# A change to a kernel

A Trainium2 kernel in raw Bass. Each change is traced through the code before it is run; then its result is given, and at the end why.

## The inputs

From the reference program:

~~~python
D_MODEL = 1024
BATCH = 1
SEQ = 512
DEPTH = 1
N_MIXERS = 2
N_ATTN_LAYERS = (DEPTH + N_MIXERS - 1) // N_MIXERS
N_FOURIER_LAYERS = DEPTH // N_MIXERS
N_DIFF_HEADS = 8
DIFF_HEAD_DIM = D_MODEL // N_DIFF_HEADS // 2
DIFF_V_DIM = 2 * DIFF_HEAD_DIM
Q_BLOCK = 128
N_FOURIER_GROUPS = 4
FOURIER_GROUP_DIM = D_MODEL // N_FOURIER_GROUPS
N_EXPERT_GROUPS = 4
EXPERTS_PER_GROUP = 4
N_EXPERTS = N_EXPERT_GROUPS * EXPERTS_PER_GROUP
EXPERT_TOP_K = 2
D_EXPERT = D_MODEL // 2
N_ADA = 6
ADA_INIT_SCALE = 0.5
EPS = 1e-6
DEPTH_2 = 2
N_ATTN_HEADS = 8
HEAD_DIM = D_MODEL // 16
ATTN_DIM = N_ATTN_HEADS * HEAD_DIM
FORGET_BIAS_MEAN = 3.0
POOL_WINDOWS = (2, 4, 8, 16)
N_POOL_GROUPS = len(POOL_WINDOWS)
POOL_GROUP_DIM = D_MODEL // 8
POOL_DIM = N_POOL_GROUPS * POOL_GROUP_DIM
EVEN_IN_DIM = 3 * ATTN_DIM + N_ATTN_HEADS + POOL_DIM
EVEN_MIX_DIM = ATTN_DIM + POOL_DIM
CONV_DIM = D_MODEL
CONV_WIDTH = 31
D_FF = 2816
FFN_CONV_WIDTH = 3
N_EVEN = (DEPTH_2 + 1) // 2
def setup_inputs(seed=0):
    out = dict(first_inputs(seed))
    for name, value in second_inputs(seed + 1).items():
        if name != "x":
            out[name + "_2"] = value
    return out
def setup_inputs(seed=0):
    import zlib
    import numpy as np
    out = dict(_drawn_inputs(seed))
    spreads = {}
    factors = {'norm_mix': 5.969,
     'norm_ffn': 4.306,
     'attn_lam_q1': 200.0,
     'attn_lam_k1': 53.16,
     'attn_lam_q2': 8.0,
     'attn_lam_k2': 8.0,
     'attn_subln': 6.316,
     'router_group_b': 8.0,
     'router_expert_b': 8.0,
     'even_q_norm_g_2': 6.118,
     'even_k_norm_g_2': 4.964,
     'odd_dw_b_2': 3.254,
     'odd_ln_b_2': 6.627,
     'ffn_conv_b_2': 3.172}
    for name, (base, spread) in spreads.items():
        noise = np.random.default_rng([zlib.crc32(name.encode()), seed]).standard_normal(out[name].shape)
        drawn = base * np.exp(spread * noise) if base else spread * noise
        out[name] = __import__('jax').numpy.asarray(drawn.astype(out[name].dtype))
    for name, factor in factors.items():
        out[name] = (out[name] * factor).astype(out[name].dtype)
    return out
~~~

## The kernel

This version passes the check below. Parts that the changes do not touch are left out, as marked.

~~~python
from contextlib import ExitStack
import concourse.bass as bass
from concourse import mybir
F32 = mybir.dt.float32
F32R = mybir.dt.float32r
I32 = mybir.dt.int32
U32 = mybir.dt.uint32
ALU = mybir.AluOpType
ACT = mybir.ActivationFunctionType
AX = mybir.AxisListType
P = 128
T = 512
NT = T // P
D = 1024
KC = D // P
H = 8
DH = 64
NE = 16
NG = 4
# ... lines 20 to 22 left out
FC = FF // P
WIN = (2, 4, 8, 16)
TAPS = 31
SLOTS = 4
AHEAD = 2
# ... lines 28 to 36 left out
POOL_TAPS = 9
# ... lines 38 to 40 left out
class Cols:
    def __init__(self, widths):
        self.at, self.n = {}, 0
        for name, w in widths:
            self.at[name] = (self.n, w)
            self.n += w
    def __getitem__(self, name):
# ... lines 48 to 54 stand in the diff
              ("q_norm", 1), ("k_norm", 1), ("pool_scale", NG), ("odd_norm", KC), ("dw_b", KC),
              ("ln_g", KC), ("ln_b", KC), ("dw_w", KC * TAPS), ("ffn_norm", 2 * KC),
              ("ffn_w", 2 * FC * 2 * 3), ("ffn_b", 2 * FC * 2)])
class Stream:
    def __init__(self, sem, name, src, raw, hi, lo):
# ... lines 60 to 63 left out
        self.used = sem(f"{name}_used")
# ... lines 65 to 70 left out
    def split_hi(self, act, i, c):
        s = c % SLOTS
        act.wait_ge(self.loaded[s], i * 16 + 16 * (c // SLOTS + 1))
        act.wait_ge(self.used, i * SLOTS + (c + 1))
        act.activation(self.hi[:, s, :], self.raw[:, s, :], ACT.Copy).then_inc(self.hi_done, 1)
    def split_lo(self, dve, i, c):
        s = c % SLOTS
        dve.wait_ge(self.hi_done, i * SLOTS + (c + 1))
        dve.tensor_tensor(self.lo[:, s, :], self.raw[:, s, :], self.hi[:, s, :].bitcast(F32),
                          ALU.subtract).then_inc(self.lo_done, 1)
    def ready(self, pe, i, c):
        pe.wait_ge(self.lo_done, i * SLOTS + (SLOTS + c + 1))
    def multiplied(self, eng, i, c):
        eng.wait_ge(self.used, i * SLOTS + (SLOTS + c + 1))
    def parts(self, c, k, n=P):
        s = c % SLOTS
        return self.hi[:, s, k * n:(k + 1) * n], self.lo[:, s, k * n:(k + 1) * n]
class ExpertStream:
    def __init__(self, sem, src, ring, hi, lo, loaded):
# ... lines 90 to 93 left out
        self.used = sem("m_used")
    def load(self, sp, base, i, c):
        sp.wait_ge(self.lo_done, base + (c + 1))
        sp.dma_start(self.ring[:, c], self.src[bass.ds(i, 1), c]).then_inc(self.loaded[c][0], 16)
    def split_hi(self, act, base, lap, c):
        loaded, before = self.loaded[c % RING]
        act.wait_ge(loaded, lap * 16 + (before + 16 * (c // RING + 1)))
        act.wait_ge(self.used, base + (c + 1))
        act.activation(self.hi[c % PARTS_M], self.ring[:, c % RING], ACT.Copy).then_inc(self.hi_done, 1)
    def split_lo(self, dve, base, c):
        dve.wait_ge(self.hi_done, base + (c + 1))
        dve.tensor_tensor(self.lo[c % PARTS_M], self.ring[:, c % RING], self.hi[c % PARTS_M].bitcast(F32),
                          ALU.subtract).then_inc(self.lo_done, 1)
    def ready(self, pe, base, c):
        pe.wait_ge(self.lo_done, base + (RING + c + 1))
    def multiplied(self, eng, base, c):
        eng.wait_ge(self.used, base + (PARTS_M + c + 1))
    def parts(self, c, k, n):
        return self.hi[c % PARTS_M][:, k * n:(k + 1) * n], self.lo[c % PARTS_M][:, k * n:(k + 1) * n]
def build(nc, a, out):
    ctx = ExitStack()
    with ctx:
        def sb(name, shape, dt=F32, stack=ctx):
            return stack.enter_context(nc.sbuf_tensor(name, shape, dt))
        def sem(name):
            return ctx.enter_context(nc.semaphore(name))
        const = sb("const", [P, CONST.n])
        param = sb("param", [P, PARAM.n])
        x = sb("x", [P, KC, T])
        with ExitStack() as st:
            h_hi = sb("h_hi", [P, KC, T], F32R, stack=st)
            h_lo = sb("h_lo", [P, KC, T], F32R, stack=st)
# ... lines 126 to 131 stand in the diff
        mod = sb("mod", [P, 6 * KC])
        scale1 = sb("scale1", [P, KC])
        scale2 = sb("scale2", [P, KC])
        cond = sb("cond", [P, KC])
        gain_e = sb("gain_e", [P, KC])
        scrap = sb("scrap", [P, 1])
        at_p = tmp
# ... lines 139 to 153 left out
        lam_prod = sb("lam_prod", [P, 2])
        lam_exp = sb("lam_exp", [P, 2])
        neg_lam = sb("neg_lam", [P, 2])
        subln = sb("subln", [P, 1])
        o_ssq = sb("o_ssq", [P, NT, H])
        o_std = sb("o_std", [P, NT, H])
# ... lines 160 to 177 stand in the diff
                qk_sq = sb("qk_sq", [P, KC, T], stack=st2)
            c_rows = sb("c_rows", [P, H, T], stack=st)
            v2 = sb("v2", [P, NT, T], stack=st)
            u2 = sb("u2", [P, NG, 16 + T], stack=st)
# ... lines 182 to 209 left out
        with ExitStack() as st:
# ... lines 211 to 235 left out
            m_lo = sb("m_lo", [P, PARTS_M - SLOTS, 1024], F32R, stack=st)
            e_x = [e_x0, sb("e_x1", [P, D], stack=st)]
            e_y = [e_y0, sb("e_y1", [P, D], stack=st)]
        h_dram = nc.dram_tensor("h_dram", (T, D), F32, kind="Internal").ap()
# ... lines 240 to 245 stand in the diff
        def PR(name, i=0, w=None):
            s = PARAM[name]
            return param[:, s] if w is None else param[:, s.start + i:s.start + i + w]
        def PR_at(name, i, per=1, off=0):
            s = PARAM[name]
            at = i * per + (s.start + off)
            return param[:, at:at + 1] if isinstance(i, int) else param[:, bass.ds(at, 1)]
        sa = Stream(sem, "a", a["w_a"], raw, w_hi, w_lo)
# ... lines 254 to 257 left out
        in_ada = [sem(f"in_ada{q}") for q in range(4)]
        fetched = [sem(f"fetched{s}") for s in range(2)]
# ... lines 260 to 264 left out
        ada_step, mod_cols, mod_done = sems("ada_step mod_cols mod_done")
        adb_step = sem("adb_step")
# ... lines 267 to 269 left out
        acc_free, v_out = sems("acc_free v_out")
        lam_step, lam_mm, lam_e = sems("lam_step lam_mm lam_e")
        hd_ready, s_ready, s_free, nm_ready, exp_ready = sems("hd_ready s_ready s_free nm_ready exp_ready")
        r_ready, c_ready, a1_ready, a_ready = sems("r_ready c_ready a1_ready a_ready")
        tr_ready, pt_ready, o_ready, o_copied, o_squared = sems("tr_ready pt_ready o_ready o_copied o_squared")
# ... lines 275 to 300 left out
        def _(sp):
            sp.dma_start(const[:], a["const"]).then_inc(in_const, 16)
# ... lines 303 to 305 left out
            for q in range(4):
                sp.dma_start(ada[:, q], a["ada_a"][q]).then_inc(in_ada[q], 16)
# ... lines 308 to 334 left out
        def _(act):
            norm = [0]
            def rms_square(n, j, k, ready=None, src=x, sem=x_new):
                if ready is not None:
                    act.wait_ge(sem, ready + j + 1)
# ... lines 340 to 343 left out
            def two_squares(ready):
                for j, k in enumerate(LAST_FIRST):
                    if j == KC - 2:
                        sqrt_table()
                    act.wait_ge(x_new, ready + j + 1)
                    for half in range(2):
                        act.wait_ge(sq_free, KC * 2 + 2 * j + half + 1)
                        act.activation(tmp[:, (2 * j + half) % 4], x[:, k], ACT.Square,
                                       scale=PR("norm_final", k, 1) if half else 1.0).then_inc(sq_done, 1)
            def sqrt_table():
                act.activation(scrap[:], C("one"), ACT.Sqrt)
            def rms_squares(n, ready=None, src=x, order=range(KC), sem=x_new):
                for j, k in enumerate(order):
                    rms_square(n, j, k, ready, src, sem)
# ... lines 358 to 363 left out
            def rms_std(n):
                act.wait_ge(sq_free, 4 + KC * (n + 1))
                act.activation(std, ps[:, SSQ, 0:P], ACT.Sqrt, bias=C("eps"), scale=1.0 / D).then_inc(std_done, 1)
            def hi_parts(at, bias=None):
                for k in range(KC):
                    act.wait_ge(t_done, at + k + 1)
                    if bias is None:
                        ins = act.activation(h_hi[:, k], tmp[:, k % 4], ACT.Copy)
                    else:
                        ins = act.activation(h_hi[:, k], tmp[:, k % 4], ACT.Identity, bias=bias(k))
                    ins.then_inc(hhi_done, 1)
            act.wait_ge(in_const, 48)
            act.activation(cond[:], PR("c"), ACT.Silu).then_inc(cond_done, 1)
            act.wait_ge(in_x, 16)
            rms_squares(0)
# ... lines 379 to 401 stand in the diff
                    act.activation(at_p[:, t % 2 * 2 + half], at_p[:, t % 2 * 2 + half], ACT.Exp,
                                   bias=at_nm[:, t % 2, half:half + 1],
                                   accum_out=at_sum[:, t % 2, half:half + 1]).then_inc(exp_ready, 1)
            def evict_turned(i, t):
                act.wait_ge(tr_ready, i * 8 + (2 + t + 1))
                act.wait_ge(o_ready, i * 8 + (t + 1))
                act.activation(at_pt[:, t % 2], ps[:, 4 + t % 2].rearrange("p (k c) -> p k c", k=NT), ACT.Copy)\
                   .then_inc(pt_ready, 1)
            def squares_of_o(i, t):
                act.wait_ge(o_copied, i * 8 + (2 + t + 1))
                act.wait_ge(o_squared, i * 8 + (t + 1))
                act.activation(junk[:, t % 2], o[:, t % NT, bass.ds((i * 2 + t // NT) * P, P)], ACT.Square,
# ... lines 414 to 424 stand in the diff
            exps(0, 1)
            evict_turned(0, 0)
            with act.Fori(0, H // 2 - 1) as i:
# ... lines 428 to 430 left out
            act.activation(o_std[:], o_ssq[:], ACT.Sqrt, bias=C("eps"), scale=1.0 / P).then_inc(o_std_done, 1)
            for k in range(KC):
                act.wait_ge(o_tr, k + 1)
                act.activation(h_hi[:, k], ps[:, k % 4], ACT.Copy, scale=subln[:, 0:1]).then_inc(hhi_done, 1)
# ... lines 435 to 443 left out
            act.activation(r44[:, 1], r44[:, 0], ACT.Exp).then_inc(route_exp, 1)
            act.wait_ge(route_sel, 2)
            act.activation(r4[:, 9], r4[:, 8], ACT.Exp).then_inc(route_exp, 1)
            act.sem_inc(silu_done, 1)
            act.sem_inc(y_evicted, 1)
            act.wait_ge(rounds_done, 1)
            n_rounds = act.value_load(rounds[0:1, 0:1], min_val=1, max_val=NT)
            def expert_tokens_hi(n):
                act.wait_ge(e_turned, n + 3)
                act.activation(e_hi[:].rearrange("p (b k) c -> p b (k c)", b=2), ps[:, 0:2], ACT.Copy).then_inc(e_hi_done, 1)
# ... lines 454 to 457 left out
            def hidden_hi(n):
                act.wait_ge(hid_turned, n + 2)
                act.activation(hid_hi[:].rearrange("p f c -> p (f c)"), ps[:, 4], ACT.Copy).then_inc(hid_hi_done, 1)
            def evict_y(base, c, n, s):
                sm.multiplied(act, base, c)
                act.wait_ge(y_free, n + 1)
                act.activation(e_y[s][:].rearrange("p (b c) -> p b c", b=2), ps[:, 5:7], ACT.Copy).then_inc(y_evicted, 1)
# ... lines 465 to 496 left out
            act.activation(std, ps[:, SSQ, 0:P], ACT.Sqrt, bias=C("eps"), scale=1.0 / D).then_inc(std_done, 1)
            act.wait_ge(rms_step, 2)
            act.activation(std, rms_t[:, 1], ACT.Sqrt, bias=C("eps")).then_inc(std_done, 1)
            act.sem_inc(q2_done, 2)
            act.wait_ge(w2_in, 32)
            act.activation(wf_hi[:], w_f[:], ACT.Copy).then_inc(wf_hi_done, 1)
# ... lines 503 to 505 left out
            with act.Fori(0, 2) as i:
                for c in range(SLOTS):
                    sb_.split_hi(act, i, c + AHEAD)
                    sb_.multiplied(act, i, c)
                    act.activation(k2[:, bass.ds(i * SLOTS + c, 1)], ps[:, c % 2:c % 2 + 1], ACT.Copy).then_inc(q2_done, 1)
# ... lines 511 to 580 left out
            def ffn_act(f, n, t_at, i0, c0):
                rms_std(n)
                hi_parts(t_at)
                with act.Fori(0, 2 * FC // SLOTS) as it:
                    for c in range(SLOTS):
# ... lines 586 to 589 left out
                        act.activation(tmp[:, c], ps[:, c], ACT.Identity,
                                       scale=PR_at("ffn_w", it, 6, 3 * p + (f * 2 + val) * 3 * FC + 2),
                                       bias=PR_at("ffn_b", it, 2, p + (f * 2 + val) * FC)).then_inc(tap0, 1)
                        if val:
# ... lines 594 to 596 left out
                            act.activation(gv_hi[:, bass.ds(it * 2 + p, 1)], tmp[:, c:c + 1], ACT.Copy).then_inc(ghi_done, 1)
# ... lines 598 to 608 left out
            with act.Fori(0, KC // 2) as it:
                for c in range(SLOTS):
                    sb_.split_hi(act, it + 22, 2 + c + AHEAD)
                    if c % 2:
# ... lines 613 to 617 left out
                        for j in range(PE_TAPS):
                            act.activation(diag[:, p, j], C("ident"), ACT.Copy,
                                           scale=PR_at("dw_w", it, 2 * TAPS, p * TAPS + POOL_TAPS + j))\
                               .then_inc(diag_done, 1)
                        act.wait_ge(glu_done, it * 2 + (2 + p + 1))
                        act.activation(part[:, p], glu[:, p, 0:T], ACT.Copy,
                                       scale=PR_at("dw_w", it, 2 * TAPS, p * TAPS)).then_inc(prod_done, 1)
                        for j in range(1, POOL_TAPS):
                            n = p * (POOL_TAPS - 1) + j - 1
                            act.wait_ge(part_step, it * (2 * POOL_TAPS - 2) + (n + 1))
                            act.activation(prod[:, n % 4], glu[:, p, j:j + T], ACT.Copy,
                                           scale=PR_at("dw_w", it, 2 * TAPS, p * TAPS + j)).then_inc(prod_done, 1)
            rms_squares(7, ready=0, src=conv, sem=centred)
            rms_std(7)
            for k in range(KC):
                act.wait_ge(t_done, 5 * KC + k + 1)
                act.activation(act_out[:, k], tmp[:, k % 4], ACT.Silu, bias=PR("ln_b", k, 1)).then_inc(ln_silu, 1)
                act.wait_ge(ln_silu, k + 1)
                act.activation(h_hi[:, k], act_out[:, k], ACT.Copy).then_inc(hhi_done, 1)
# ... lines 637 to 639 left out
        def _(pe):
# ... lines 641 to 648 left out
            def spread(rows, bank):
                for t in range(NT):
                    last = pe.matmul(ps[:, bank, t * P:(t + 1) * P], C("pick", t * P, P), rows, start=True, stop=True,
                                     skip_group_check=True)
# ... lines 653 to 658 left out
            def parts_made(k, at):
                pe.wait_ge(hlo_done, at + k + 1)
            def product(dst, w, k, first, last, src_hi=None, src_lo=None):
                hi, lo = w
                a_hi = h_hi[:, k] if src_hi is None else src_hi
                a_lo = h_lo[:, k] if src_lo is None else src_lo
                pe.matmul(dst, hi, a_hi, start=first, stop=False, skip_group_check=True)
                pe.matmul(dst, hi, a_lo, start=False, stop=False, skip_group_check=True)
                return pe.matmul(dst, lo, a_hi, start=False, stop=last, skip_group_check=True)
            def product_t(dst, w, k, t, first, last):
                hi, lo = w
                tok = slice(t * P, (t + 1) * P)
                pe.matmul(dst, h_hi[:, k, tok], hi, start=first, stop=False, skip_group_check=True)
                pe.matmul(dst, h_lo[:, k, tok], hi, start=False, stop=False, skip_group_check=True)
                return pe.matmul(dst, h_hi[:, k, tok], lo, start=False, stop=last, skip_group_check=True)
            pe.sem_inc(sa.used, SLOTS)
            pe.sem_inc(sq_free, 4)
            pe.wait_ge(ones_done, 1)
            pe.wait_ge(in_const, 48)
            rms_sums(0)
            pe.wait_ge(ada_step, KC)
            for m in range(2 * KC):
# ... lines 681 to 717 stand in the diff
                    last = pe.matmul(ps[:, t % 2 * 2 + half], hd_qk[d, j, 0, q * P:(q + 1) * P], hd_qk[d, j, 1, :],
                                     start=True, stop=True, skip_group_check=True)
                last.then_inc(s_ready, 1)
            def turn(i, t):
                pe.wait_ge(a_ready, i * 8 + (t + 1))
                pe.wait_ge(pt_ready, i * 8 + (t + 1))
                for k in range(NT):
                    last = pe.transpose(ps[:, 4 + t % 2, k * P:(k + 1) * P], at_p[:, t % 2 * 2, k * P:(k + 1) * P],
                                        C("ident"))
# ... lines 727 to 748 stand in the diff
            scores(0, 1)
            turn(0, 0)
            with pe.Fori(0, H // 2 - 1) as i:
                attention_pe(i, True)
# ... lines 753 to 760 left out
            for i in range(6, 8):
                for c in range(SLOTS):
# ... lines 763 to 770 left out
                    last.then_inc(sa.used, 1)
# ... lines 772 to 798 left out
            def turn_tokens(pair, n, s):
                pe.wait_ge(fetched[s], pair * 16 + (ADB_FETCHED + 16))
# ... lines 801 to 804 left out
            def expert_in(base, c0, bank):
                for b in range(4):
# ... lines 807 to 813 left out
                    last.then_inc(sm.used, 1)
# ... lines 815 to 820 left out
            def expert_down(base, c0, n):
                pe.wait_ge(hid_lo_done, n + 2)
                pe.wait_ge(y_evicted, n + 1)
                for f in range(FEC):
# ... lines 825 to 831 left out
                    last.then_inc(sm.used, 1)
# ... lines 833 to 849 left out
            with pe.Fori(0, n_rounds) as r:
                with pe.Fori(0, NE // 2) as m:
                    for s in range(2):
                        pe.wait_ge(onehot_done, r * NE + m * 2 + (s + 1))
                        for t in range(NT):
                            last = pe.matmul(ps[:, SSQ, bass.ds(m * 8 + s * 4, 4)], onehot[:, s, t],
                                             tok_table[:, t, bass.ds(m * 2 + s, 1)], start=(t == 0), stop=(t == NT - 1),
                                             skip_group_check=True)
# ... lines 858 to 876 left out
            for t in range(NT):
                pe.wait_ge(y_added, t + 1)
                for k in LAST_FIRST:
                    ins = pe.transpose(ps[:, k, t * P:(t + 1) * P], y_tok[:, 0, t, k * P:(k + 1) * P], C("ident"))
# ... lines 881 to 966 left out
            def g_scores(i, t):
# ... lines 968 to 974 left out
                pe.matmul(ps[:, t % 2, q * P:(q + 1) * P], C("ident"), C("causal"), start=False, stop=True,
                          skip_group_check=True).then_inc(g_s, 1)
# ... lines 977 to 1026 left out
            for g in range(NG):
# ... lines 1028 to 1030 left out
                pe.matmul(ps[:, 2 + g % 2], w_pool[:, g], win[:, g, 16:], start=True, stop=True,
                          skip_group_check=True).then_inc(pool_mm, 1)
# ... lines 1033 to 1073 left out
            def chunk_pair(it, first):
                for c in range(SLOTS):
# ... lines 1076 to 1081 left out
                    last.then_inc(sb_.used, 1)
# ... lines 1083 to 1086 left out
            pe.sem_inc(pe_taps, 2)
# ... lines 1088 to 1099 left out
        def _(dve):
            def rms_spread(n, mean=False):
                if mean:
                    dve.wait_ge(sq_free, 4 + KC * (n + 1))
                    dve.tensor_scalar(rstd, ps[:, SSQ, 0:P], 1.0 / D, None, ALU.mult).then_inc(rstd_done, 1)
# ... lines 1105 to 1107 left out
            def normalise(h_at, gain, bias=None):
# ... lines 1109 to 1111 left out
                def lo(k):
                    dve.wait_ge(hhi_done, h_at + k + 1)
                    if bias is None:
                        ins = dve.tensor_tensor(h_lo[:, k], tmp[:, k % 4], h_hi[:, k].bitcast(F32), ALU.subtract)
                    else:
                        ins = dve.scalar_tensor_tensor(out=h_lo[:, k], in0=tmp[:, k % 4], scalar=bias(k),
                                                       in1=h_hi[:, k].bitcast(F32), op0=ALU.add, op1=ALU.subtract)
                    ins.then_inc(hlo_done, 1)
# ... lines 1120 to 1125 left out
            dve.memset(ones[:], 1.0).then_inc(ones_done, 1)
            dve.sem_inc(sa.lo_done, SLOTS)
            dve.sem_inc(s_free, 2)
            dve.sem_inc(o_copied, 2)
# ... lines 1130 to 1134 left out
            for k in range(KC):
                dve.wait_ge(in_ada[k // 2], 16)
                if k == 0:
                    ins = dve.tensor_scalar(ada_acc[:], ada[:, 0, 0], cond[:, 0:1], None, ALU.mult)
                else:
                    dve.wait_ge(ada_step, k)
                    ins = dve.scalar_tensor_tensor(out=ada_acc[:], in0=ada[:, k // 2, k % 2], scalar=cond[:, k:k + 1],
                                                   in1=ada_acc[:], op0=ALU.mult, op1=ALU.add)
                ins.then_inc(ada_step, 1)
            rms_spread(0)
            dve.wait_ge(mod_cols, 1)
            dve.tensor_tensor(mod[:, 0:2 * KC], ps[:, SSQ, 16:16 + 2 * KC], PR("ada_b", 0, 2 * KC), ALU.add)\
               .then_inc(mod_done, 1)
            dve.wait_ge(mod_done, 1)
            dve.scalar_tensor_tensor(out=scale1[:], in0=mod[:, KC:2 * KC], scalar=1.0, in1=PR("norm_mix"),
                                     op0=ALU.add, op1=ALU.mult).then_inc(mod_done, 1)
            dve.wait_ge(mod_done, 2)
            dve.wait_ge(rb_done, 1)
# ... lines 1153 to 1177 stand in the diff
            dve.tensor_scalar(neg_lam[:, 1:2], neg_lam[:, 0:1], LAM_INIT, None, ALU.subtract).then_inc(lam_step, 1)
            dve.tensor_scalar(subln[:], PR("subln"), 1.0 - LAM_INIT, None, ALU.mult).then_inc(lam_step, 1)
# ... lines 1180 to 1186 stand in the diff
                for half in range(2):
                    last = dve.tensor_tensor_reduce(
                        out=at_p[:, t % 2 * 2 + half], in0=ps[:, t % 2 * 2 + half],
                        in1=hd_bias[:, t % 8 // NT, (NT - 1 - q) * P:(NT - 1 - q) * P + T], scale=1.0, scalar=-BIG,
                        op0=ALU.add, op1=ALU.max, accum_out=at_m[:, t % 2, half:half + 1])
                last.then_inc(s_free, 1)
                dve.wait_ge(s_free, i * 8 + (2 + t + 1))
                dve.tensor_scalar(at_nm[:, t % 2], at_m[:, t % 2], -1.0, None, ALU.mult).then_inc(nm_ready, 1)
            def combined(i, t):
# ... lines 1196 to 1199 left out
                dve.tensor_scalar(at_p[:, 2 * s], at_p[:, 2 * s], at_r[:, s, 0:1], None, ALU.mult).then_inc(a1_ready, 1)
                dve.tensor_scalar(at_c[:, s], at_r[:, s, 1:2], neg_lam[:, 1:2], None, ALU.mult).then_inc(c_ready, 1)
                dve.wait_ge(a1_ready, i * 8 + (t + 1))
                dve.wait_ge(c_ready, i * 8 + (t + 1))
                dve.scalar_tensor_tensor(out=at_p[:, 2 * s], in0=at_p[:, 2 * s + 1], scalar=at_c[:, s, 0:1],
# ... lines 1205 to 1218 stand in the diff
            combined(0, 0)
# ... lines 1220 to 1225 stand in the diff
            dve.wait_ge(o_copied, 2 + NT * H)
            for t in range(NT):
                ot = o[:, t].rearrange("p (h c) -> p h c", h=H)
                dve.tensor_tensor(ot, ot, o_r[:, t].unsqueeze(2).broadcast_to([P, H, P]), ALU.mult)\
# ... lines 1230 to 1242 left out
            dve.sem_inc(sm.lo_done, RING)
# ... lines 1244 to 1256 left out
            def link(ins):
                steps[0] += 1
                ins.then_inc(route, 1)
# ... lines 1260 to 1263 left out
            pri = over(C("pri"), 1, T4)
# ... lines 1265 to 1294 left out
            TE = [P, NT, NE]
            tok = over(C("tok"), 2, TE)
# ... lines 1297 to 1311 left out
            dve.tensor_scalar(iota_r[:], C("iota"), 1.0, None, ALU.add).then_inc(iota_done, 1)
# ... lines 1313 to 1556 left out
            dve.sem_inc(conv_done, 4)
            dve.sem_inc(glo_done, 2)
# ... lines 1559 to 1564 left out
            dve.sem_inc(glu_done, 2)
            def at(ap, q):
                return ap[:, q:q + 1] if isinstance(q, int) else ap[:, bass.ds(q, 1)]
            def taps_dve(it, p):
                q = it * 2 + p
                own, fresh = ps[:, 4 + p:5 + p], ps[:, RB:RB + 1]
                for n in range(DVE_TAPS):
# ... lines 1572 to 1576 left out
                    if n == 0:
                        ins = dve.tensor_scalar(fresh, src, w, PR_at("dw_b", it, 2, p), ALU.mult, ALU.add)
                    else:
# ... lines 1580 to 1583 left out
                        ins = dve.scalar_tensor_tensor(out=dst, in0=src, scalar=w, in1=acc, op0=ALU.mult, op1=ALU.add)
                    ins.then_inc(dve_tap, 1)
# ... lines 1586 to 1610 left out
            for k in range(KC):
                dve.tensor_tensor(conv[:, k], conv[:, k], ps[:, RB], ALU.subtract).then_inc(centred, 1)
            rms_spread(7)
            dve.wait_ge(rb_done, 8)
            for k in range(KC + 2):
                if k < KC:
                    if k >= 4:
                        dve.wait_ge(ln_silu, k - 3)
                    dve.scalar_tensor_tensor(out=tmp[:, k % 4], in0=conv[:, k], scalar=PR("ln_g", k, 1), in1=ps[:, RB],
# ... lines 1620 to 1623 left out
                       .then_inc(hlo_done, 1)
            add_projected(26, 2)
            ffn_dve(1, 8, 6 * KC + NG, 28, 2)
        @block.gpsimd
# ... lines 1628 to 1652 stand in the diff
            with pool.Fori(1, H // 2) as i:
                stage_head(i, 0)
                stage_head(i, 1)
            pool.sem_inc(idx_ready, 1)
            pool.sem_inc(y_free, 2)
# ... lines 1658 to 1665 left out
            def gather(r, e, s, copied):
# ... lines 1667 to 1671 left out
                pool.indirect_dma_start(e_x[s][:], None, h_dram, bass.IndirectOffsetOnAxis(ap=src_e[:, s:s + 1], axis=0),
                                        bounds_check=T - 1, oob_is_err=False).then_inc(fetched[s], 16)
# ... lines 1674 to 1706 left out
            def g_stage(i, j, wait=True):
# ... lines 1708 to 1710 left out
                one = (lambda ap, n: ap[:, n]) if isinstance(i, int) else (lambda ap, n: ap[:, bass.ds(n, 1)])
                pool.tensor_copy(hd2_qk[:, j, 0], one(k2, i)).then_inc(g_hd, 1)
                pool.tensor_copy(hd2_qk[:, j, 1], one(k2, i + KC // 2)).then_inc(g_hd, 1)
                pool.tensor_copy(hd2_v[:, j], v2[:, :, bass.ds(i * P, P)]).then_inc(g_hd, 1)
# ... lines 1715 to 1737 left out
            pool.sem_inc(part_done, 2)
            pool.sem_inc(part_step, 4)
# ... lines 1740 to 1748 left out
def columns(v):
    import numpy as np
    return np.ascontiguousarray(np.reshape(v, (-1, P)).T)
def constants():
    import numpy as np
    p = np.arange(P)[:, None]
    c = np.arange(P)[None, :]
    f = np.zeros((P, CONST.n), np.float32)
    f[:, CONST["ident"]] = p == c
    f[:, CONST["before"]] = p < c
    f[:, CONST["upto"]] = p <= c
    f[:, CONST["dist"]] = np.abs(p - (np.arange(2 * T - P)[None, :] - (T - P)))
# ... lines 1761 to 1767 stand in the diff
    f[:, CONST["eps"]] = EPS
    f[:, CONST["half"]] = (p // DH == np.arange(2)) / DH
    f[:, CONST["one"]] = 1.0
    f[:, CONST["pick"]] = np.repeat(p == 32 * np.arange(NT)[None, :], P, 1)
    return f
def by_columns(w):
    k, m = w.shape[0] // P, w.shape[1] // P
    return w.reshape(k, P, m, P).transpose(2, 1, 0, 3).reshape(m, P, k * P)
# ... lines 1776 to 1781 stand in the diff
    dn = [by_rows(down[e], D) for e in range(NE)]
    order = [gu[0]]
    for e in range(1, NE):
        order += [gu[e], dn[e - 1]]
    return np.concatenate(order + [dn[NE - 1]]).reshape(NE, RING, P, 1024)
def pairs(w, n):
    return by_columns(w).reshape(2, n, P, -1).transpose(1, 0, 2, 3).reshape(2 * n, P, -1)
def stream_b(g):
    import numpy as np
# ... lines 1791 to 1795 left out
def kernel(**inputs):
# ... lines 1797 to 1804 left out
    for name, key in (("c", "c"), ("ada_b", "ada_b"), ("norm_mix", "norm_mix"), ("norm_ffn", "norm_ffn"),
                      ("norm_final", "norm_final"), ("subln", "attn_subln"), ("even_norm", "even_norm_g_2"),
                      ("pool_scale", "even_pool_scale_2"), ("odd_norm", "odd_norm_g_2"), ("dw_b", "odd_dw_b_2"),
                      ("ln_g", "odd_ln_g_2"), ("ln_b", "odd_ln_b_2"), ("ffn_norm", "ffn_norm_g_2"),
                      ("ffn_b", "ffn_conv_b_2")):
# ... lines 1810 to 1815 left out
    put("k_norm", np.tile(g["even_k_norm_g_2"][0], 2)[:, None])
    put("dw_w", g["odd_dw_w_2"][0].reshape(TAPS, KC, P).transpose(2, 1, 0).reshape(P, -1))
    put("ffn_w", g["ffn_conv_w_2"].reshape(2, 3, 2 * FC, P).transpose(3, 0, 2, 1).reshape(P, -1))
    w_in = g["attn_w_in"][0]
    ada = g["ada_w"][0].reshape(KC, P, 6, D)
    arrays = {
        "const": constants(),
        "param": par,
        "x": np.ascontiguousarray(g["x"][0].T.reshape(KC, P, T).transpose(1, 0, 2)),
# ... lines 1825 to 1832 stand in the diff
        "w_m": expert_blocks(g["expert_w_gate"][0], g["expert_w_up"][0], g["expert_w_down"][0]),
        "w_pool": np.ascontiguousarray(g["even_w_pool_2"][0].transpose(1, 0, 2)),
        "w_f": np.ascontiguousarray(g["even_w_in_2"][0][:, 3 * T:3 * T + H].reshape(KC, P, H).transpose(1, 0, 2)),
# ... lines 1836 to 1845 left out
~~~

## The check

Each version is built for the chip and then run in the instruction-level simulator with its race detector on. The run must end, and the outputs must be finite and agree with the reference within bounds. A version can fail by a data race, a semaphore race, a deadlock, NaN or inf, wrong values, a read of memory that it has not written, or a refusal by the build. The simulator fills memory that was never written with NaN and refuses most reads of bytes that still belong to an earlier tile. The race detector takes semaphore waits and drains, with what follows from them, as order. Queue order serves between TensorE's matmuls and transposes, except in the row-tile case below; on another engine it does not order a compute instruction's write after an earlier compute instruction's read, whatever the distance. It also counts as data races, when nothing orders them, two engines on one PSUM bank and 32-partition quadrant, reads included; two matmuls from different row tiles of one tiling mode into one bank and quadrant; and two Pool instructions in which different Q7 cores both read or both write the same 16 partitions, the cores being counted from each operand's start partition. A wait on an engine's compute instruction covers its earlier compute instructions. Most reads of SBUF or PSUM bytes last written under another tensor's name are refused, padding included.

## Change 1, to the kernel above

~~~diff
--- before.py
+++ after.py
@@ -48,7 +48,7 @@
         a, w = self.at[name]
         return slice(a, a + w)
 CONST = Cols([("ident", P), ("before", P), ("upto", P), ("dist", 2 * T - P), ("causal", P),
-              ("iota", P), ("slope", H), ("qkscale", 2 * H), ("pri", NG), ("tok", NT),
+              ("iota", P), ("slope", H), ("pri", NG), ("tok", NT),
               ("invcount", NG * 16), ("eps", 1), ("half", 2), ("one", 1), ("pick", NT * P)])
 PARAM = Cols([("c", KC), ("ada_b", 6 * KC), ("norm_mix", KC), ("norm_ffn", KC), ("norm_final", KC),
               ("subln", 1), ("lam", 4), ("router_b", NG + NE), ("even_norm", KC), ("b_f", H),
@@ -126,6 +126,8 @@
             raw = sb("raw", [P, SLOTS, 1024], stack=st)
         ring = sb("ring", [P, RING, 1024])
         w_hi = sb("w_hi", [P, SLOTS, 1024], F32R)
+        with ExitStack() as st:
+            ada_acc = sb("ada_acc", [P, 2048], stack=st)
         w_lo = sb("w_lo", [P, SLOTS, 1024], F32R)
         tmp = sb("tmp", [P, 4, T])
         ones = sb("ones", [P, P])
@@ -160,18 +162,15 @@
         o_r = sb("o_r", [P, NT, H])
         with ExitStack() as st:
             ada = sb("ada", [P, 4, 2, 2048], stack=st)
-            ada_acc = sb("ada_acc", [P, 2048], stack=st)
         with ExitStack() as st:
-            qk = sb("qk", [P, 2 * H, T], stack=st)
             v = sb("v", [P, NT, D], stack=st)
-            with ExitStack() as st2:
-                adb = sb("adb", [P, 2, 2 * D], stack=st2)
-                adb_acc = sb("adb_acc", [P, 2, 2 * D], stack=st2)
             hd_qk = sb("hd_qk", [P, 2, 2, T], stack=st)
             hd_v = sb("hd_v", [P, 2, NT, P], stack=st)
             at_pt = sb("at_pt", [P, 2, NT, P], stack=st)
             o = sb("o", [P, NT, D], stack=st)
             hd_bias = sb("hd_bias", [P, 2, 2 * T - P], stack=st)
+            adb_acc = sb("adb_acc", [P, 2, 2 * D], stack=st)
+            adb = sb("adb", [P, 2, 2 * D], stack=st)
         with ExitStack() as st:
             k2 = sb("k2", [P, KC, T], stack=st)
             with ExitStack() as st2:
@@ -240,6 +239,7 @@
         y_dram = nc.dram_tensor("y_dram", (2 * T, D), F32, kind="Internal").ap()
         ps = ctx.enter_context(nc.psum_tensor("ps", [P, 8, T], F32))
         SSQ, RB = 7, 6
+        LAM_AT = T - 2
         def C(name, i=0, w=None):
             s = CONST[name]
             return const[:, s] if w is None else const[:, s.start + i:s.start + i + w]
@@ -379,23 +379,26 @@
             rms_std(0)
             sa.split_hi(act, 0, 0)
             sa.split_hi(act, 0, 1)
-            act.sem_inc(acc_free, 2)
             hi_parts(0, bias=lambda k: mod[:, k:k + 1])
-            with act.Fori(0, 2 * H // SLOTS) as i:
-                for c in range(SLOTS):
-                    sa.split_hi(act, i, c + AHEAD)
-                    sa.multiplied(act, i, c)
-                    act.activation(qk[:, bass.ds(i * SLOTS + c, 1)], ps[:, c % 2:c % 2 + 1], ACT.Copy,
-                                   scale=const[:, bass.ds(i * SLOTS + (c + CONST["qkscale"].start), 1)])\
-                       .then_inc(acc_free, 1)
-            for n in range(2):
-                for c in range(SLOTS):
-                    sa.split_hi(act, 4 + n, c + AHEAD)
-                sa.multiplied(act, 4 + n, SLOTS - 1)
+            def evict_v(n):
+                sa.multiplied(act, n, SLOTS - 1)
                 for t in range(NT):
-                    act.activation(v[:, t, n * T:(n + 1) * T], ps[:, 2 + t], ACT.Copy).then_inc(v_out, 1)
-            act.wait_ge(lam_mm, 1)
-            act.activation(lam_exp[:], ps[:, RB, 0:2], ACT.Exp).then_inc(lam_e, 1)
+                    act.activation(v[:, t, n * T:(n + 1) * T], ps[:, n * NT + t], ACT.Copy).then_inc(v_out, 1)
+            def evict_qk(i, c, j, key, bank):
+                sa.multiplied(act, i, c)
+                act.activation(hd_qk[:, j, key], ps[:, bank], ACT.Copy, scale=1.0 if key else DH ** -0.5)\
+                   .then_inc(acc_free, 1)
+            for c in range(2 * SLOTS + 3):
+                sa.split_hi(act, 0, c + AHEAD)
+                if c == SLOTS:
+                    evict_v(0)
+                if c == 2 * SLOTS:
+                    evict_v(1)
+                    act.wait_ge(lam_mm, 1)
+                    act.activation(lam_exp[:], ps[:, RB, LAM_AT:LAM_AT + 2], ACT.Exp).then_inc(lam_e, 1)
+                if c > 2 * SLOTS:
+                    evict_qk(0, c - 1, 0, c - 1 - 2 * SLOTS, c - 1 - 2 * SLOTS)
+            evict_qk(0, 2 * SLOTS + 2, 1, 0, SSQ)
             def exps(i, t):
                 for half in range(2):
                     act.wait_ge(nm_ready, i * 8 + (t + 1))
@@ -414,11 +417,16 @@
                                accum_out=o_ssq[:, t % NT, bass.ds(i * 2 + t // NT, 1)]).then_inc(o_squared, 1)
             def attention_act(i, more):
                 for t in range(8):
+                    projected = more or t < 2
+                    if more or t + 2 < 8:
+                        exps(i, t + 2)
+                    if projected and t % 2:
+                        evict_qk(i, 11 + t // 2, (1, 0, 0, 1)[t // 2], (1, 0, 1, 0)[t // 2], SSQ)
                     if more or t + 1 < 8:
                         evict_turned(i, t + 1)
-                    if more or t + 2 < 8:
-                        exps(i, t + 2)
                     squares_of_o(i, t)
+                    if projected and not t % 2:
+                        sa.split_hi(act, i, 11 + t // 2 + AHEAD)
             act.sem_inc(pt_ready, 2)
             act.sem_inc(o_squared, 2)
             exps(0, 0)
@@ -681,37 +689,46 @@
                 last = pe.matmul(ps[:, SSQ, 16 + m:17 + m], ada_acc[:, m * P:(m + 1) * P], ones[:, 0:1],
                                  start=True, stop=True, skip_group_check=True)
             last.then_inc(mod_cols, 1)
-            with pe.Fori(0, 2 * H // SLOTS) as i:
+            for n in range(2):
                 for c in range(SLOTS):
-                    sa.ready(pe, i, c)
-                    pe.wait_ge(acc_free, i * SLOTS + (c + 1))
-                    for k in range(KC):
-                        if c == 0:
-                            parts_made(k, 0)
-                        last = product(ps[:, c % 2], sa.parts(c, k), k, k == 0, k == KC - 1)
-                    last.then_inc(sa.used, 1)
-            for n in range(2):
-                if n:
-                    pe.wait_ge(v_out, NT)
-                for c in range(SLOTS):
-                    sa.ready(pe, 4 + n, c)
+                    sa.ready(pe, n, c)
                     for k in range(2):
+                        if n == 0:
+                            parts_made(2 * c + k, 0)
                         for t in range(NT):
-                            last = product_t(ps[:, 2 + t], sa.parts(c, k, T), 2 * c + k, t,
+                            last = product_t(ps[:, n * NT + t], sa.parts(c, k, T), 2 * c + k, t,
                                              c == 0 and k == 0, c == SLOTS - 1 and k == 1)
                     last.then_inc(sa.used, 1)
-            pe.wait_ge(adb_step, 2 * KC + 1)
-            for m in range(4 * KC):
-                last = pe.matmul(ps[:, SSQ, 16 + m:17 + m], adb_acc[:, m // (2 * KC), m % (2 * KC) * P:(m % (2 * KC) + 1) * P],
-                                 ones[:, 0:1], start=True, stop=True, skip_group_check=True)
-            last.then_inc(mod_cols, 1)
+            def qk_part(i, c, bank, half):
+                if half == 0:
+                    sa.ready(pe, i, c)
+                    if bank == SSQ:
+                        pe.wait_ge(acc_free, i * SLOTS + (c - 8))
+                for k in range(KC // 2 * half, KC // 2 * (half + 1)):
+                    last = product(ps[:, bank], sa.parts(c, k), k, k == 0, k == KC - 1)
+                if half:
+                    last.then_inc(sa.used, 1)
+            pe.wait_ge(v_out, NT)
+            for bank in range(2):
+                for half in range(2):
+                    qk_part(0, 2 * SLOTS + bank, bank, half)
+            pe.wait_ge(v_out, 2 * NT)
             pe.wait_ge(lam_step, 1)
-            pe.matmul(ps[:, RB, 0:2], ones[0:DH, :], lam_prod[0:DH, :], start=True, stop=True,
+            pe.matmul(ps[:, RB, LAM_AT:LAM_AT + 2], ones[0:DH, :], lam_prod[0:DH, :], start=True, stop=True,
                       skip_group_check=True).then_inc(lam_mm, 1)
+            for half in range(2):
+                qk_part(0, 2 * SLOTS + 2, SSQ, half)
+            def late_columns(m0):
+                for m in range(m0, m0 + 2 * KC):
+                    last = pe.matmul(ps[:, SSQ, 16 + m:17 + m],
+                                     adb_acc[:, m // (2 * KC), m % (2 * KC) * P:(m % (2 * KC) + 1) * P],
+                                     ones[:, 0:1], start=True, stop=True, skip_group_check=True)
+                if m0:
+                    last.then_inc(mod_cols, 1)
             def scores(i, t):
                 j, q = t % 8 // NT, t % NT
                 if q == 0:
-                    pe.wait_ge(hd_ready, i * 8 + 4 * (t // NT + 1))
+                    pe.wait_ge(acc_free, i * 4 + (2 * (t // NT) + 2))
                 pe.wait_ge(s_free, i * 8 + (t + 1))
                 for half in range(2):
                     d = slice(half * DH, (half + 1) * DH)
@@ -727,22 +744,28 @@
                 last.then_inc(tr_ready, 1)
             def values(i, t):
                 j = t // NT
+                if t % NT == 0:
+                    pe.wait_ge(hd_ready, i * 4 + 2 * (j + 1))
                 pe.wait_ge(pt_ready, i * 8 + (2 + t + 1))
                 pe.wait_ge(o_copied, i * 8 + (t + 1))
                 for k in range(NT):
-                    last = pe.matmul(ps[:, 6 + t % 2, 0:P], at_pt[:, t % 2, k], hd_v[:, j, k],
+                    last = pe.matmul(ps[:, RB, t % 2 * P:(t % 2 + 1) * P], at_pt[:, t % 2, k], hd_v[:, j, k],
                                      start=(k == 0), stop=(k == NT - 1), skip_group_check=True)
                 last.then_inc(o_ready, 1)
             def attention_pe(i, more):
                 for t in range(8):
                     if more or t + 2 < 8:
                         scores(i, t + 2)
+                    if more or t < 2:
+                        qk_part(i, 11 + t // 2, SSQ, t % 2)
                     if more or t + 1 < 8:
                         turn(i, t + 1)
                     values(i, t)
-            pe.wait_ge(v_out, 2 * NT)
-            pe.wait_ge(mod_done, 3)
-            pe.wait_ge(lam_e, 1)
+                    if not more and t in (4, 5):
+                        if t == 4:
+                            pe.wait_ge(acc_free, 2 * H)
+                            pe.wait_ge(adb_step, 2 * KC)
+                        late_columns(2 * KC * (t - 4))
             pe.sem_inc(tr_ready, 2)
             pe.sem_inc(o_ready, 2)
             scores(0, 0)
@@ -1153,25 +1176,22 @@
             normalise(0, lambda k: scale1[:, k:k + 1], bias=lambda k: mod[:, k:k + 1])
             for c in range(AHEAD):
                 sa.split_lo(dve, 0, c)
-            dve.memset(adb_acc[:], 0.0).then_inc(adb_step, 1)
-            for j in range(2):
-                with dve.Fori(0, 2) as i:
-                    for c in range(SLOTS):
-                        sa.split_lo(dve, i + 2 * j, c + AHEAD)
-                        dve.wait_ge(fetched[c % 2], i * 32 + (64 * j + 16 * (c // 2 + 1)))
-                        dve.wait_ge(adb_step, i * SLOTS + (KC * j + c + 1))
-                        dve.scalar_tensor_tensor(out=adb_acc[:, j], in0=adb[:, c % 2],
-                                                 scalar=cond[:, bass.ds(i * SLOTS + c, 1)], in1=adb_acc[:, j],
-                                                 op0=ALU.mult, op1=ALU.add).then_inc(adb_step, 1)
-            with dve.Fori(4, 6) as i:
-                for c in range(SLOTS):
-                    sa.split_lo(dve, i, c + AHEAD)
-            dve.wait_ge(mod_cols, 2)
-            dve.tensor_tensor(mod[:, 2 * KC:6 * KC], ps[:, SSQ, 16:16 + 4 * KC], PR("ada_b", 2 * KC, 4 * KC), ALU.add)\
-               .then_inc(mod_done, 1)
-            dve.wait_ge(mod_done, 3)
-            dve.scalar_tensor_tensor(out=scale2[:], in0=mod[:, 4 * KC:5 * KC], scalar=1.0, in1=PR("norm_ffn"),
-                                     op0=ALU.add, op1=ALU.mult).then_inc(mod_done, 1)
+            def late_row(n):
+                j, k = n // KC, n % KC
+                dve.wait_ge(fetched[n % 2], 16 * (n // 2 + 1))
+                if k == 0:
+                    ins = dve.tensor_scalar(adb_acc[:, j], adb[:, n % 2], cond[:, 0:1], None, ALU.mult)
+                else:
+                    dve.wait_ge(adb_step, n)
+                    ins = dve.scalar_tensor_tensor(out=adb_acc[:, j], in0=adb[:, n % 2], scalar=cond[:, k:k + 1],
+                                                   in1=adb_acc[:, j], op0=ALU.mult, op1=ALU.add)
+                ins.then_inc(adb_step, 1)
+            n = 0
+            for c in range(2 * SLOTS + 3):
+                sa.split_lo(dve, 0, c + AHEAD)
+                for _ in range(2 if c % 2 else 1):
+                    late_row(n)
+                    n += 1
             dve.wait_ge(lam_e, 1)
             dve.tensor_tensor(neg_lam[:, 0:1], lam_exp[:, 1:2], lam_exp[:, 0:1], ALU.subtract).then_inc(lam_step, 1)
             dve.wait_ge(lam_step, 3)
@@ -1180,7 +1200,7 @@
             dve.wait_ge(lam_step, 5)
             def biased(i, t):
                 q = t % NT
-                dve.wait_ge(hd_ready, i * 8 + 4 * (t // NT + 1))
+                dve.wait_ge(hd_ready, i * 4 + 2 * (t // NT + 1))
                 dve.wait_ge(s_ready, i * 8 + (t + 1))
                 dve.wait_ge(tr_ready, i * 8 + (t + 1))
                 dve.memset(carrier[:, t % 2:t % 2 + 1], 0.0)
@@ -1205,14 +1225,16 @@
                                          in1=at_p[:, 2 * s], op0=ALU.mult, op1=ALU.add).then_inc(a_ready, 1)
             def copy_o(i, t):
                 dve.wait_ge(o_ready, i * 8 + (2 + t + 1))
-                dve.tensor_copy(o[:, t % NT, bass.ds((i * 2 + t // NT) * P, P)], ps[:, 6 + t % 2, 0:P])\
+                dve.tensor_copy(o[:, t % NT, bass.ds((i * 2 + t // NT) * P, P)], ps[:, RB, t % 2 * P:(t % 2 + 1) * P])\
                    .then_inc(o_copied, 1)
             def attention_dve(i, more):
                 for t in range(8):
+                    if more or t + 2 < 8:
+                        biased(i, t + 2)
                     if more or t + 1 < 8:
                         combined(i, t + 1)
-                    if more or t + 2 < 8:
-                        biased(i, t + 2)
+                    if (more or t < 2) and not t % 2:
+                        sa.split_lo(dve, i, 11 + t // 2 + AHEAD)
                     copy_o(i, t)
             biased(0, 0)
             biased(0, 1)
@@ -1220,6 +1242,12 @@
             with dve.Fori(0, H // 2 - 1) as i:
                 attention_dve(i, True)
             attention_dve(H // 2 - 1, False)
+            dve.wait_ge(mod_cols, 2)
+            dve.tensor_tensor(mod[:, 2 * KC:6 * KC], ps[:, SSQ, 16:16 + 4 * KC], PR("ada_b", 2 * KC, 4 * KC), ALU.add)\
+               .then_inc(mod_done, 1)
+            dve.wait_ge(mod_done, 3)
+            dve.scalar_tensor_tensor(out=scale2[:], in0=mod[:, 4 * KC:5 * KC], scalar=1.0, in1=PR("norm_ffn"),
+                                     op0=ALU.add, op1=ALU.mult).then_inc(mod_done, 1)
             dve.wait_ge(o_std_done, 1)
             dve.reciprocal(o_r[:], o_std[:]).then_inc(o_r_done, 1)
             dve.wait_ge(o_r_done, 1)
@@ -1628,25 +1656,19 @@
         def _(pool):
             def settle(slot):
                 return pool.tensor_tensor(pool_carrier[:, slot:slot + 1], C("one"), C("one"), ALU.mult)
-            pool.wait_ge(ada_step, KC)
-            pool.wait_ge(mod_cols, 1)
+            pool.wait_ge(in_ada[3], 16)
             for n in range(2 * KC):
                 if n >= 2:
-                    pool.wait_ge(adb_step, n)
+                    pool.wait_ge(adb_step, n - 1)
                 pool.dma_start(adb[:, n % 2], a["ada_b4"][n]).then_inc(fetched[n % 2], 16)
             def stage_head(i, j, wait=True):
                 h = i * 2 + j
                 if wait:
                     pool.wait_ge(o_ready, i * 8 + (2 + 4 * (j - 1)))
-                one = (lambda ap, n: ap[:, n]) if isinstance(i, int) else (lambda ap, n: ap[:, bass.ds(n, 1)])
-                pool.tensor_copy(hd_qk[:, j, 0], one(qk, h)).then_inc(hd_ready, 1)
-                pool.tensor_copy(hd_qk[:, j, 1], one(qk, h + H)).then_inc(hd_ready, 1)
                 pool.tensor_copy(hd_v[:, j], v[:, :, bass.ds(h * P, P)]).then_inc(hd_ready, 1)
                 pool.tensor_tensor(hd_bias[:, j], C("dist"),
                                    const[:, bass.ds(h + CONST["slope"].start, 1)].broadcast_to([P, 2 * T - P]),
                                    ALU.mult).then_inc(hd_ready, 1)
-            pool.wait_ge(adb_step, 2 * KC + 1)
-            pool.wait_ge(acc_free, 2 + 2 * H)
             pool.wait_ge(v_out, 2 * NT)
             stage_head(0, 0, wait=False)
             stage_head(0, 1, wait=False)
@@ -1761,7 +1783,6 @@
     f[:, CONST["causal"]] = np.where(c <= p, 0.0, -BIG)
     f[:, CONST["iota"]] = c
     f[:, CONST["slope"]] = -2.0 ** (-8.0 * np.arange(1, H + 1) / H)
-    f[:, CONST["qkscale"]] = np.repeat([DH ** -0.5, 1.0], H)
     f[:, CONST["pri"]] = NG - np.arange(NG)
     f[:, CONST["tok"]] = p + P * np.arange(NT)
     f[:, CONST["invcount"]] = np.concatenate([1.0 / np.minimum(np.arange(1, 17), w) for w in WIN])
@@ -1776,6 +1797,9 @@
 def by_rows(w, n):
     r = 1024 // n
     return w.reshape(-1, r, P, n).transpose(0, 2, 1, 3).reshape(-1, P, 1024)
+def by_heads(q, k):
+    import numpy as np
+    return np.stack([by_columns(q), by_columns(k)], 1).reshape(2 * H, P, -1)
 def expert_blocks(gate, up, down):
     import numpy as np
     gu = [np.concatenate([by_rows(gate[e], FE), by_rows(up[e], FE)]) for e in range(NE)]
@@ -1825,8 +1849,8 @@
         "ada_a": np.ascontiguousarray(ada[:, :, 0:2].reshape(4, 2, P, 2 * D).transpose(0, 2, 1, 3)),
         "ada_b4": np.ascontiguousarray(ada[:, :, 2:6].reshape(KC, P, 2, 2 * D).transpose(2, 0, 1, 3)
                                        .reshape(2 * KC, P, 2 * D)),
-        "w_a": np.concatenate([by_columns(w_in[:, :2 * D]), by_rows(w_in[:, 2 * D:2 * D + T], T),
-                               by_rows(w_in[:, 2 * D + T:], T), by_columns(g["attn_w_out"][0])])
+        "w_a": np.concatenate([by_rows(w_in[:, 2 * D:2 * D + T], T), by_rows(w_in[:, 2 * D + T:], T),
+                               by_heads(w_in[:, :D], w_in[:, D:2 * D]), by_columns(g["attn_w_out"][0])])
                  .reshape(-1, SLOTS, P, 1024),
         "w_r": np.concatenate([g["router_group_w"][0], g["router_expert_w"][0].reshape(D, NE)], 1)
                  .reshape(KC, P, NG + NE).transpose(1, 0, 2).copy(),
~~~

### Trace

1. Diff hunks in order.
- CONST loses `qkscale`, as do `constants()` and its reader.
- `ada_acc` moves under `w_lo`. `qk` is dropped, and `adb_acc` and `adb` follow `hd_bias`. `LAM_AT` = 510.
- ACT: `evict_v` reads banks 0-3, then 4-7. `evict_qk` writes `hd_qk` directly from banks 0, 1 and SSQ and counts `acc_free`. `attention_act` gains evictions and `sa.split_hi`, and `exps` moves ahead of `evict_turned`.
- PE: the v chunks come first, then `qk_part`, lam at bank 6 columns 510-511, and `late_columns`. `values` goes to bank RB columns 0-255. The waits of `scores` and `values` change.
- DVE: `late_row` replaces the memset and loops. `attention_dve` is reordered and gains `sa.split_lo`. `mod` and `scale2` move after attention.
- Pool: `adb` is fetched earlier, and `stage_head` gives 2 increments per head.
- Host: `by_heads`, and a new order of `w_a`.

2. Weight order. `by_rows` of [1024, 512] gives 4 chunks each, so chunks 0-7 are v. `by_heads` gives q0, k0, q1, k1 and so on as chunks 8-23. The output projection is 24-31, which still matches `for i in range(6, 8)`. In attention, chunk i*4 + 11 + t//2 gives 11 (k1), 12 (q2), 13 (k2), 14 (q3). The tuples (1,1), (0,0), (0,1), (1,0) agree.

3. Memory. From the shared base, `v` 16 KiB, `hd_qk` 8, `hd_v` 4, `at_pt` 4, `o` 16 and `hd_bias` 7 make 55 KiB. `adb_acc` ends at 71 and `adb` at 87. `ada` spans 0-64 KiB, so `adb` clears it. `adb_acc` overlaps it, but DVE has passed `mod_done` by then, which follows its reads of `ada`. The old stack was 32 + 55 = 87 KiB, so there is no growth. `ada_acc` covers `w_lo` slots 0 and 1. The first `split_lo` follows `normalise`, which follows `mod_cols` 1, so PE has finished reading it.

4. `late_row`. For c = 0..10, six even trips take one row and five odd trips take two, 16 in total. Pool waits `adb_step >= n - 1`, meaning row n-2 is done, which is right without the memset's count. `fetched` still reaches 128 per slot.

5. PE and ACT prologue. `evict_v(0)` needs `used` 8 (chunk 3) while PE fills banks 4-7. Chunk 8 waits `v_out` 4. At c = 8 ACT waits `lam_mm`. PE reaches it after chunks 8 and 9, whose splits came at c = 6 and 7. Chunk 10 waits `acc_free >= 2`, supplied by the evictions of chunks 8 and 9. Neither engine is stuck. The prologue splits chunks 0 to 12, so `sa.hi_done` stands at 13. The printed DVE waits, `i * SLOTS + (c + 1)`, show that this counter has no head start.

6. `acc_free` in attention: `scores(0, 4)` wants 4 and gets it from the eviction at t = 1. `scores(0, 8)` wants 6 and gets it from t = 3 and 5. The final `acc_free` is 3 + 12 + 1 = 16 = `2 * H`, so `late_columns` can pass that wait.

7. `values` now alternates two column ranges of one bank, RB, while the `o_copied` wait still allows two in flight. Can `copy_o(t-1)` read bank 6 while `values(t)` writes it? In the loop PE issues `turn(i, t + 1)` first. It waits on `combined(t+1)`, which DVE issues after `copy_o(t-1)`, so the pair is ordered. In the last block at t = 7 there is no `turn`. `values(3, 7)` waits `o_copied >= 32`, which is 30 copies, so only up to t = 5. `pt_ready` for t = 7 goes back to `combined(3, 7)`, issued before `copy_o(3, 6)`. Nothing orders `copy_o(3, 6)` and `values(3, 7)` on one bank and quadrant. The Trainium skill's page "PSUM — Partial Sum Buffer" counts that as a collision even at disjoint columns. This is a fault if execution gets there.

8. The new splits inside attention, trip i = 0, t = 0. ACT issues `exps(0, 2)`, then `evict_turned(0, 1)`, then `squares_of_o(0, 0)`, then `sa.split_hi(act, 0, 13)`. DVE issues `biased(0, 2)`, `combined(0, 1)`, then `sa.split_lo(dve, 0, 13)`, then `copy_o(0, 0)`. Do the two orders meet?
- `split_lo` waits `hi_done >= 0 * 4 + 14`. The count is 13, and the fourteenth increment is the one from ACT's `split_hi` of chunk 13.
- That `split_hi` stands behind `squares_of_o(0, 0)`, whose first line is `act.wait_ge(o_copied, i * 8 + (2 + t + 1))`, that is 3.
- `o_copied` has 2 from `dve.sem_inc(o_copied, 2)`. The third increment comes from `copy_o(0, 0)`, which DVE issues after `split_lo`.
So ACT waits for DVE's `copy_o(0, 0)`, and DVE waits for ACT's `split_hi` of chunk 13.

9. Can another increment break the ring? `hi_done` of stream a is raised only in `split_hi`, by ACT, one per chunk. `o_copied` is raised in `copy_o` and by the initial 2. An extra unseen 1 on `hi_done` would let DVE's earlier waits pass one chunk early in the passing code. An extra one on `o_copied` would break the exact final `dve.wait_ge(o_copied, 2 + NT * H)`. Both waits sit in each engine's own in-order stream, so neither engine can step past.

10. Are earlier steps of this trip reached? `biased(0, 2)` needs `s_ready` 3 and `tr_ready` 3. PE issues `turn(0, 0)` before the loop and `scores(0, 2)` first in it, with `s_free` 3 supplied by `biased(0, 0)`. `exps(0, 2)` then passes. `combined(0, 1)` has its exponentials from the prologue. `turn(0, 1)` gets `a_ready` 2, so `evict_turned(0, 1)` passes with `o_ready` 2. `values(0, 0)` finishes once Pool staged head 0, whose condition `v_out` 8 holds. ACT and DVE therefore both arrive at the ring.

11. Weighing. The ring of step 8 closes in the first attention trip on every schedule. The bank conflict of step 7 lies in the last trip of the last head pair, which is never executed. The forecast is a hang, with ACT at `o_copied >= 3` and DVE at `hi_done >= 14`.

Verdict before the run: it deadlocks (chance of passing: 2 in 100).

### Result

The version deadlocked.

~~~text
DeadlockException: Deadlock detected!
simulate(): machine quiescent with 6 timeline(s) still parked — deadlock:
  Core 0: ACT waits for DVE, DVE waits for ACT.
  The program has branches, so an instruction said to be still to come may never run.
  Core 0: ACT is stuck at I-441 (RegisterAlu, just before kernel.py:416): o_copied (Sem164) is 2 and must be >= 3. DVE I-7408 (TensorCopy, kernel.py:1228) would add 1, but comes 2 instructions after I-7406, where DVE is stuck; 15 more instructions would add to it.
  Core 0: DVE is stuck at I-7406 (TensorTensor, kernel.py:79): a_hi_done (Sem104) is 13 and must be >= 14. ACT I-466 (Activation, kernel.py:75) would add 1, but comes 5 instructions after I-441, where ACT is stuck; 10 more instructions would add to it.
  Core 0: PE is stuck at I-2997 (EventSemaphore, just before kernel.py:742): a_ready (Sem160) is 2 and must be >= 3. DVE I-7402 (TensorScalarPtr, kernel.py:1224) adds 1 on each pass of its loop, and DVE is stuck in that loop at I-7406; 14 more instructions would add to it.
  Core 0: PL is stuck at I-10717 (FusedRegOps, just before kernel.py:1668): o_ready (Sem163) is 3 and must be >= 6. PE I-2978 (Matmult, kernel.py:752) adds 1 on each pass of its loop, and PE is stuck in that loop at I-2997; 15 more instructions would add to it.
  Core 0: SP is stuck at I-10446 (FusedRegOps, just before kernel.py:70): a_lo_done (Sem105) is 17 and must be >= 18. DVE I-7406 (TensorTensor, kernel.py:79) would add 1, but DVE is stuck at it; 10 more instructions would add to it.
~~~

## Trying a fix

Step 8's ring: ACT holds at `o_copied` 2 of 3, DVE at `a_hi_done` 13 of 14. A repair must put `copy_o` before DVE's `split_lo`. Step 7's unordered `copy_o(3, 6)` and `values(3, 7)` need a wait for the previous copy too.

~~~diff
--- before.py
+++ after.py
@@ -748,5 +748,5 @@
                     pe.wait_ge(hd_ready, i * 4 + 2 * (j + 1))
                 pe.wait_ge(pt_ready, i * 8 + (2 + t + 1))
-                pe.wait_ge(o_copied, i * 8 + (t + 1))
+                pe.wait_ge(o_copied, i * 8 + (t + 2))
                 for k in range(NT):
                     last = pe.matmul(ps[:, RB, t % 2 * P:(t % 2 + 1) * P], at_pt[:, t % 2, k], hd_v[:, j, k],
@@ -1234,7 +1234,7 @@
                     if more or t + 1 < 8:
                         combined(i, t + 1)
+                    copy_o(i, t)
                     if (more or t < 2) and not t % 2:
                         sa.split_lo(dve, i, 11 + t // 2 + AHEAD)
-                    copy_o(i, t)
             biased(0, 0)
             biased(0, 1)
~~~

`copy_o(i, t)` needs only `values(i, t)`, so ACT passes `squares_of_o` and reaches `split_hi`; `split_lo` follows. With a head start of 2, `o_copied >= i * 8 + t + 2` means exactly the copy of t-1, and that copy never needs `values(i, t)`. Chunks stay two ahead of PE. The remaining risk is a hidden race after attention, where left-out lines reuse the moved tiles' bytes. Chance of passing: 82 in 100.

The patched version passed the check.

The run confirms that both loops end with correct values; it was not run on a chip. The patch cures the ring. The `o_copied` wait gives up an overlap of `copy_o(3, 6)` with `values(3, 7)`, and neither hunk was tested alone. "A repair must put `copy_o` before DVE's `split_lo`" is too strong: by the printed code, moving ACT's `split_hi` ahead of `squares_of_o` also breaks the ring. The forecast's race after attention was a guess at left-out lines.

## Why change 1 failed

The deciding rule comes from the code, and the first run bears it out: an engine does not pass a wait in its own stream, so two engines stop when each one's producer stands behind a wait for the other's. The kernel before the change had no weight splits in its attention loops, which kept ACT and DVE clear of this ring. The Trainium skill's page "Debugging Trainium Hangs" lists unsatisfiable semaphore waits as a cause of hangs, so a chip would hang too.

The trace in hindsight. Step 8 decided it, and step 10 holds: PE was parked in `turn(0, 2)`, past the work that step 10 lists. Step 9 holds as well: the message gives the counts as it forecast them, 2 and 13.

No run shows the second fault, the one that step 7 found. The failing version stopped before it, and the patched version has the longer wait: `values(3, 7)` now needs `o_copied >= 33`, which takes in `copy_o(3, 6)`. For the other steps of attention the `a_ready` wait in `turn(i, t + 1)` already gave that order. Before the change, `6 + t % 2` put adjacent steps in different banks.

To carry over. When a new hand-over is interleaved into a loop where engines already hand work to each other, write out each engine's order, for the first trip and for any trip that differs, and check that no producer stands behind a wait for something that another engine issues only after consuming what it produces, directly or through further engines.
